# A change to a kernel

A Trainium2 kernel in raw Bass. Each change is traced through the code before it is run; then its result is given, and at the end why.

## The inputs

From the reference program:

~~~python
D_MODEL = 2048
BATCH = 1
SEQ = 256
DEPTH = 2
HEAD_DIM = 128
A_HEADS = 8
A_WIDTH = A_HEADS * HEAD_DIM
DILATED_BRANCHES = ((128, 1), (512, 4), (2048, 16))
A_QBLOCK = 128
B_WIDTH = D_MODEL - A_WIDTH
B_GROUP = 16
B_GROUPS = B_WIDTH // B_GROUP
B_STATE = 64
DT_MIN = 1e-3
DT_MAX = 1e-1
C_HEADS = D_MODEL // HEAD_DIM
C_WIDTH = C_HEADS * HEAD_DIM
GRID_W = 64
NA_ROWS_MAX = 8
NA_COLS = 16
T5_BUCKETS = 32
T5_MAX_DISTANCE = 1024
D_FF = 4 * D_MODEL
RMS_EPS = 1e-6
NEG_INF = -1e30
N_EVEN = (DEPTH + 1) // 2
N_ODD = DEPTH // 2
kernel_name = "hybrid_dilated_s5_neighbourhood_encoder"
_drawn_inputs = setup_inputs
def setup_inputs(seed: int = 0) -> dict:
    key = jax.random.key(seed)
    ks = jax.random.split(key, 22)
    f32 = jnp.float32
    nrm = lambda k, shape, sc: (jax.random.normal(k, shape, f32) * sc)
    lam_im_init = jnp.pi * jnp.arange(B_STATE, dtype=f32)
    return {
        "x": nrm(ks[0], (BATCH, SEQ, D_MODEL), 1.0),
        "t5_bias": nrm(ks[1], (T5_BUCKETS, A_HEADS), 0.5),
        "ab_w_in": nrm(ks[2], (N_EVEN, D_MODEL, 3 * A_WIDTH + B_WIDTH), D_MODEL ** -0.5),
        "ab_w_out": nrm(ks[3], (N_EVEN, A_WIDTH + B_WIDTH, D_MODEL), (A_WIDTH + B_WIDTH) ** -0.5),
        "s5_lam_re": -0.5 + nrm(ks[4], (N_EVEN, 2, B_GROUPS, B_STATE), 0.01),
        "s5_lam_im": lam_im_init + nrm(ks[5], (N_EVEN, 2, B_GROUPS, B_STATE), 0.01),
        "s5_log_step": jax.random.uniform(ks[6], (N_EVEN, 2, B_GROUPS), f32,
                                          minval=math.log(DT_MIN), maxval=math.log(DT_MAX)),
        "s5_b_re": nrm(ks[7], (N_EVEN, B_GROUPS, B_STATE, B_GROUP), (2 * B_GROUP) ** -0.5),
        "s5_b_im": nrm(ks[8], (N_EVEN, B_GROUPS, B_STATE, B_GROUP), (2 * B_GROUP) ** -0.5),
        "s5_c_re": nrm(ks[9], (N_EVEN, 2, B_GROUPS, B_GROUP, B_STATE), (2 * B_STATE) ** -0.5),
        "s5_c_im": nrm(ks[10], (N_EVEN, 2, B_GROUPS, B_GROUP, B_STATE), (2 * B_STATE) ** -0.5),
        "s5_d": nrm(ks[11], (N_EVEN, B_WIDTH), 1.0),
        "s5_w_glu": nrm(ks[12], (N_EVEN, B_WIDTH, B_WIDTH), B_WIDTH ** -0.5),
        "c_w_qkv": nrm(ks[13], (N_ODD, D_MODEL, 3 * C_WIDTH), D_MODEL ** -0.5),
        "c_w_out": nrm(ks[14], (N_ODD, C_WIDTH, D_MODEL), C_WIDTH ** -0.5),
        "c_rpb": nrm(ks[15], (N_ODD, C_HEADS, 2 * NA_ROWS_MAX - 1, 2 * NA_COLS - 1), 0.5),
        "norm_mix": 1.0 + nrm(ks[16], (DEPTH, D_MODEL), 0.02),
        "norm_mlp": 1.0 + nrm(ks[17], (DEPTH, D_MODEL), 0.02),
        "mlp_w1": nrm(ks[18], (DEPTH, D_MODEL, D_FF), D_MODEL ** -0.5),
        "mlp_w2": nrm(ks[19], (DEPTH, D_FF, D_MODEL), D_FF ** -0.5),
        "norm_final": 1.0 + nrm(ks[20], (D_MODEL,), 0.02),
    }
def setup_inputs(seed=0):
    import zlib
    import numpy as np
    out = dict(_drawn_inputs(seed))
    spreads = {}
    factors = {'s5_lam_re': 8.0,
     's5_b_re': 3.516,
     's5_b_im': 3.508,
     's5_c_re': 3.501,
     's5_c_im': 3.49,
     'norm_mix': 6.109,
     'norm_final': 2.842}
    for name, (base, spread) in spreads.items():
        noise = np.random.default_rng([zlib.crc32(name.encode()), seed]).standard_normal(out[name].shape)
        drawn = base * np.exp(spread * noise) if base else spread * noise
        out[name] = __import__('jax').numpy.asarray(drawn.astype(out[name].dtype))
    for name, factor in factors.items():
        out[name] = (out[name] * factor).astype(out[name].dtype)
    return out
~~~

## The kernel

This version passes the check below. Parts that the changes do not touch are left out, as marked.

~~~python
from contextlib import ExitStack
import numpy as np
import concourse.bass as bass
from concourse import mybir
F32 = mybir.dt.float32
F32R = mybir.dt.float32r
ALU = mybir.AluOpType
ACT = mybir.ActivationFunctionType
AX_X = mybir.AxisListType.X
P = 128
D = 2048
T = 256
# ... lines 13 to 17 left out
QUARTER = FF // 4
# ... lines 19 to 22 left out
NT = 8
LC = 4
NC = T // LC
NQ = 4
QP = NPAIR // NQ
# ... lines 28 to 30 left out
LAGS = 2 * LC - 1
# ... lines 32 to 38 left out
BLK = 256
SUBK = 4
# ... lines 41 to 44 left out
C3 = float(np.float32(TWO_PI - C1 - C2))
GELU_A = 0.044715
GELU_B = float(np.sqrt(2.0 / np.pi))
# ... lines 48 to 54 stand in the diff
J_QKV1 = J_MLP0 + 64
J_OUT1 = J_QKV1 + 24
J_MLP1 = J_OUT1 + 8
# ... lines 58 to 65 stand in the diff
RING = {("B", k): k for k in range(4)} | {("C", k): 4 + k for k in range(4)} | {("T5", 0): 8}
for _name in (("W", 0), ("W", 1), ("IN", 0), ("W", 2), ("IN", 1), ("W", 3), ("IN", 2), ("IN", 3)):
    for _b in range(4):
        RING[_name + (_b,)] = len(RING)
RING_ALL = len(RING)
LAM, ARG, POWERS = 2, 3, 54
# ... lines 72 to 79 stand in the diff
    return o[:, h, part, :] if isinstance(h, int) else o[:, bass.ds(h, 1), part, :].rearrange("p o t -> p (o t)")
def build(nc, ins, out):
    ctx = ExitStack()
    KB = 1024
    arena = (nc.sbuf_base + 31) // 32 * 32
    def at(name, shape, off, dt=F32):
        return nc.alloc_sbuf_tensor_at(name, shape, dt, offset=arena + int(off))
    with ctx:
        def sem(name):
            return ctx.enter_context(nc.semaphore(name))
        raw = at("raw", [P, 4, SUBK, BLK], 0)
        whl = at("whl", [P, 4, SUBK, 2, BLK], 16 * KB, F32R)
# ... lines 92 to 96 left out
        ysum = at("ysum", [P, 2, T], 98 * KB)
# ... lines 98 to 105 left out
        U0 = 102 * KB
# ... lines 107 to 109 left out
        tmpd = at("tmpd", [P, QG, LC, CH], U0 + 28 * KB)
        fa = at("fa", [P, 2, NG, LC, CH], U0 + 32 * KB)
# ... lines 112 to 118 left out
        ptab = at("ptab", [P, 2, 2, LC, NG], U0 + 42 * KB)
        aw = at("aw", [P, 2, LC, NG], U0 + 46 * KB)
        wst = at("wst", [P, 2, 2, QG, LC, CH], U0 + 48 * KB)
        prm = at("prm", [P, 16, NG], U0 + 60 * KB)
        qk_a = at("qk_a", [P, 2, HA, T], U0 + 64 * KB)
        unat = at("unat", [P, NT, LC, NC], U0 + 64 * KB)
        cn = at("cn", [P, CH, 2, NST], U0 + 72 * KB)
        v_a = at("v_a", [P, 2, HA * HD], U0 + 80 * KB)
        tmpf = at("tmpf", [P, QG, LC, CH], U0 + 80 * KB)
        af = at("af", [P, 2, LC, NG], U0 + 84 * KB)
# ... lines 129 to 131 left out
        mloc = at("mloc", [P, NPAIR, LC, CH], U0 + 88 * KB)
        ct = at("ct", [P, 2, NG, CH], U0 + 96 * KB)
        kst = at("kst", [P, NG // 4, LAGS, CH], U0 + 96 * KB)
        u = at("u", [P, NT, T], U0 + 96 * KB)
        a1 = at("a1", [P, NPAIR, 2, 2], U0 + 104 * KB)
        a2 = at("a2", [P, NPAIR, 2, 2], U0 + 104.5 * KB)
        em = at("em", [P, CH], U0 + 105 * KB)
        di = at("di", [P, CH], U0 + 105.125 * KB)
# ... lines 140 to 145 stand in the diff
        xin2 = [at("xin2a", [P, D], U0 + 88 * KB), at("xin2b", [P, D], U0 + 54 * KB)]
        rpbw = at("rpbw", [HC, 7, RPB_PAD], U0 + 92 * KB)
        ssum = at("ssum", [P, T], U0 + 84.75 * KB)
# ... lines 149 to 162 left out
        psum = ctx.enter_context(nc.psum_tensor("psum", [P, 8, 512], F32))
        t5_dram = nc.dram_tensor("t5_rel", [P * HA, 512], F32).ap()
        rpb_dram = nc.dram_tensor("rpb_pad", [GRID_W, HC, 7 * RPB_PAD], F32).ap()
        u_dram = nc.dram_tensor("u_rows", [HA * HD, LC * NC], F32).ap()
        y_dram = nc.dram_tensor("y_rows", [HA * HD, LC * NC], F32).ap()
        k_dram = nc.dram_tensor("k_rows", [NG, CH, LAGS * CH], F32).ap()
        raw_in = [sem(f"raw_in{s}") for s in range(4)]
# ... lines 170 to 178 left out
        hi_done = sem("hi_done")
        lo_done = sem("lo_done")
        xf_done = sem("xf_done")
        subs_used = sem("subs_used")
        half_done = sem("half_done")
        tiles_out = sem("tiles_out")
# ... lines 185 to 206 left out
        round_mm, y_back, y2_done = sem("round_mm"), sem("y_back"), sem("y2_done")
        y_out = sem("y_out")
        t5_ones, t5_rep = sem("t5_ones"), sem("t5_rep")
# ... lines 210 to 217 stand in the diff
        bias_masked = sem("bias_masked")
        qkv_scaled, qkv_hi, qkv_ready = sem("qkv_scaled"), sem("qkv_hi"), sem("qkv_ready")
# ... lines 220 to 229 left out
        def mlp_stream(layer, j0):
            w1, w2 = ins["mlp_w1"][layer], ins["mlp_w2"][layer]
            for qu in range(4):
                cols = slice(QUARTER * qu, QUARTER * (qu + 1))
                yield (j0 + 16 * qu, 8, w1[:, cols])
                yield (j0 + 16 * qu + 8, 8, w2[cols, :])
        STREAM = [(J_OUT0, 8, w_out0)]
# ... lines 237 to 240 left out
        def _(sp):
# ... lines 242 to 256 left out
            def raw_slot(n):
                if n >= 4:
                    if J_NAT0 <= (n - 4) // 4 < J_NAT1:
                        sp.wait_ge(subs_used, n - 3)
                    else:
                        sp.wait_ge(lo_done, split_subs(n - 3))
            def load_first(n):
# ... lines 264 to 267 left out
                sp.dma_start(raw[:, s], w.rearrange("(k p) n -> p k n", p=P)[:, SUBK * s:SUBK * (s + 1), c * BLK:(c + 1) * BLK]) \
                    .then_inc(raw_in[s], 16)
            def load_glu(g):
                raw_slot(4 * J_GLU + g)
                src = w_glu.rearrange("(k p) n -> p k n", p=P)[:, SUBK * (g % 2):SUBK * (g % 2 + 1), g // 2 * BLK:(g // 2 + 1) * BLK]
                sp.dma_start(raw[:, g % 4], src).then_inc(raw_in[g % 4], 16)
            def store_u(jb):
                sp.wait_ge(tiles_out, 2 * (jb + 1))
# ... lines 276 to 319 left out
            def load_x_again(tt):
                if tt == 0:
                    sp.wait_ge(round_mm, NROUND)
                else:
                    sp.wait_ge(gelu_out, NT)
# ... lines 325 to 362 left out
            for j0, n, w in STREAM:
                wk = w.rearrange("(k p) n -> p k n", p=P)
                if j0 == J_QKV1:
                    sp.wait_ge(rpb_out, 16 * 4)
                    with sp.Fori(0, n // 6) as i:
                        for p in range(24):
# ... lines 369 to 373 left out
                            sp.wait_ge(lo_done, i * 24 + split_subs(4 * j0 + p - 3))
                            src = wk[:, SUBK * s:SUBK * (s + 1),
                                     bass.ds(i * (2 * BLK) + (block % 3 * D + block // 3 * BLK), BLK)]
                            sp.dma_start(raw[:, s], src).then_inc(raw_in[s], 16)
# ... lines 378 to 380 left out
                    sp.dma_start(rpbw[:, :, 48:48 + RPB_COLS], ins["c_rpb"][0, :, 4:11, :]).then_inc(rpb_in, 16)
                if J_MLP0 <= j0 < J_QKV1 and (j0 - J_MLP0) % 16 == 8:
# ... lines 383 to 388 stand in the diff
                        sp.dma_start(raw[:, s], src).then_inc(raw_in[s], 16)
            for g in range(8):
# ... lines 391 to 395 left out
        def _(pool):
# ... lines 397 to 400 left out
            def norm_squares(n):
                for kt in range(KT):
# ... lines 403 to 409 left out
                    nc.gpsimd.tensor_tensor(ssum[:], ssum[:], sq[:], ALU.add).then_inc(ssum_done, 1)
# ... lines 411 to 418 left out
            re4, im4 = [ptab[:, k, 1, LC - 1].rearrange("p (q g) -> p q g", g=2) for k in range(2)]
# ... lines 420 to 427 left out
            for h in range(HC):
                pool.wait_ge(bias_in[h % 2], 32 * HA // 2 + 64 * (h // 2 + 1))
                nc.gpsimd.tensor_tensor(bias_c[:, h % 2], bias_c[:, h % 2], neg_c[:], ALU.add).then_inc(bias_masked, 1)
# ... lines 431 to 433 left out
        def _(a):
# ... lines 435 to 449 left out
            nc.scalar.activation(tok[:, 0:2], tok[:, 0:2], ACT.Sqrt, bias=eps_c, scale=1.0 / D).then_inc(tok_std, 1)
            a.wait_ge(par_step, ARG)
# ... lines 452 to 469 stand in the diff
                high(i, j0, jb, 3)
                if not last:
                    for s in range(3):
                        high(i, j0, jb + 1, s)
                take_halves(i, j0, jb)
            def residual_blocks(j0, n, gains, first=0):
                for b in range(first, 8):
# ... lines 477 to 481 left out
                    take_halves(0, j0 + b, 0)
            def input_high(n, gains, tiles):
                for kt in tiles:
                    a.wait_ge(x_ready, X_BEFORE[n] + kt + 1)
                    nc.scalar.activation(act[:, kt, 0, :], x[:, kt], ACT.Copy,
                                         scale=gcol[:, gains + kt:gains + kt + 1]).then_inc(act_hi, 1)
            def rms(n):
                a.wait_ge(norm_mm, n)
                nc.scalar.activation(rstd[:], psum[:, 7, 0:T], ACT.Sqrt, bias=eps_c, scale=1.0 / D).then_inc(norm_std, 1)
                if n == 2:
                    nc.scalar.activation(tok[:, 0:2], psum[:, 7, T:T + 2], ACT.Sqrt, bias=eps_c,
                                         scale=1.0 / D).then_inc(tok_std, 1)
            def mlp(n, j0, gains, next_gains=None):
# ... lines 495 to 499 left out
                take_halves(0, j0, 0)
# ... lines 501 to 504 left out
                if next_gains is None:
# ... lines 506 to 517 left out
            for kt in range(KT):
# ... lines 519 to 521 left out
                nc.scalar.activation(act[:, kt, 0, :], psum[:, 4 + kt // 2 % 4, kt % 2 * T:(kt % 2 + 1) * T], ACT.Copy,
                                     scale=gcol[:, kt:kt + 1]).then_inc(act_hi, 1)
# ... lines 524 to 530 left out
            def take_transposed(dst, n):
                nc.scalar.activation(dst, ring(n).rearrange("p (c i g) -> p c i g", c=4, i=2), ACT.Copy).then_inc(ring_ev, 1)
# ... lines 533 to 536 left out
            def take_t5():
                bank = ring(RING["T5", 0])
                nc.scalar.activation(t5sb[:], bank, ACT.Copy).then_inc(ring_ev, 1)
            def take_w(q, b):
                p = QP * q + 2 * b
                nc.scalar.activation(wv[:, p:p + 2].rearrange("p q i s -> p (q i s)"), ring(RING["W", q, b]),
                                     ACT.Copy).then_inc(ring_ev, 1)
            def take_in(q, b):
                p, bank = QP * q + 2 * b, ring(RING["IN", q, b])
                nc.scalar.activation(wv[0:NST, p:p + 2].rearrange("p q i s -> p (q i s)"), bank[0:NST], ACT.Copy)
                back = wv[NST:P, p:p + 2].rearrange("p q i (g s) -> p (q i g) s", g=2)
                nc.scalar.activation(back, bank[NST:P].rearrange("p (q s) -> p q s", s=NC)[:, :, ::-1], ACT.Copy).then_inc(ring_ev, 1)
            def power_tables():
                a.wait_ge(par_step, POWERS)
                fwd, bwd = slice(0, NST), slice(NST, P)
                nc.scalar.activation(aw[fwd], ptab[fwd, :, 1, ::-1], ACT.Copy).then_inc(aw_done, 1)
                nc.scalar.activation(aw[bwd], ptab[bwd, :, 1], ACT.Copy).then_inc(aw_done, 1)
                for k, sign in ((0, 1.0), (1, -1.0)):
                    nc.scalar.activation(af[fwd, k], ptab[fwd, k, 0], ACT.Copy, scale=sign).then_inc(af_done, 1)
                    nc.scalar.activation(af[bwd, k], ptab[bwd, k, 0, ::-1], ACT.Copy, scale=sign).then_inc(af_done, 1)
            def take_kernel(r):
# ... lines 558 to 560 left out
                nc.scalar.activation(dst[:, :, 0:LC - 1], bwd[:, :, 0:LC - 1], ACT.Copy).then_inc(k_ev, 1)
                nc.scalar.activation(dst[:, :, LC:LAGS], fwd[:, :, 1:LC], ACT.Copy).then_inc(k_ev, 1)
            def take_round(r):
# ... lines 564 to 569 left out
                nc.scalar.activation(y2[:, :, NC - 1:NC], fwd[:, :, NC - 1:NC], ACT.Copy).then_inc(y_back, 1)
                nc.scalar.activation(y2[:, :, 0:NC - 1], bwd[:, :, NC - 2::-1], ACT.Copy).then_inc(y_back, 1)
            def take_tiles(j):
                a.wait_ge(subs_used, 4 * (j + 1))
# ... lines 574 to 579 left out
                for n in range(2):
# ... lines 581 to 588 left out
                    nc.scalar.activation(dst, src, ACT.Copy).then_inc(tiles_out, 1)
# ... lines 590 to 635 left out
            def probs_high(hh, b, pt):
                a.wait_ge(pt_tr, hh + 1)
                if not (isinstance(hh, int) and hh < 2):
                    a.wait_ge(pv_mm, hh - 1)
                nc.scalar.activation(pt[:, b, :, 0, :], psum[:, 6 + b].rearrange("p (k t) -> p k t", k=2),
                                     ACT.Copy).then_inc(pt_hi, 1)
            def out_high(hh, b, dst):
                a.wait_ge(pv_mm, hh + 1)
                nc.scalar.activation(dst, psum[:, 6 + b, 0:T], ACT.Copy).then_inc(o_hi, 1)
            def probs_back(h):
# ... lines 646 to 648 left out
                nc.scalar.activation(pt_a[:, h % 2], psum[:, 6 + h % 2].rearrange("p (k t) -> p k t", k=2),
                                     ACT.Copy).then_inc(pt_ready, 1)
# ... lines 651 to 653 left out
            def scale_probs(h):
                a.wait_ge(inv_done, h + 1)
                for qt in range(2):
                    nc.scalar.activation(ss_a[:, h % 2, qt], ss_a[:, h % 2, qt], ACT.Copy,
                                         scale=stat[:, h % 2, 2, qt:qt + 1]).then_inc(prob_done, 1)
            def gelu_tanhs(t0):
                for t in (t0, t0 + 1):
                    a.wait_ge(gelu_in, t + 1)
# ... lines 662 to 671 stand in the diff
                if g in (1, 3):
                    take_tiles(J_HEADS + g // 2)
                for n in splits[:early]:
# ... lines 675 to 677 left out
                if g + 1 < HA:
                    exps(g + 1, (g + 1) % 2, ss_a, True)
                if g >= 1:
# ... lines 681 to 708 stand in the diff
                    a.wait_ge(x_tr, g + 1)
                    nc.scalar.activation(x[:, 2 * g:2 * g + 2].rearrange("p k t -> p (k t)"), psum[:, 4 + g % 4, :],
                                         ACT.Copy).then_inc(x_ready, 2)
                if s < 3:
                    high(0, J_OUT0, 1, s)
            take_halves(0, J_OUT0, 0)
            residual_blocks(J_OUT0, 1, 32, first=1)
# ... lines 716 to 721 left out
            def qkv_blocks(turn, first=False):
                t3 = turn * 3
                for jb in range(6):
# ... lines 725 to 740 left out
                    take_halves(t3, J_QKV1, jb)
# ... lines 742 to 756 left out
            nc.scalar.activation(tok[:, 0:2], psum[:, 3, 0:2], ACT.Sqrt, bias=eps_c, scale=1.0 / D).then_inc(tok_std, 1)
# ... lines 758 to 763 left out
        def _(v):
            def ts(dst, src, c0, c1, op0=ALU.mult, op1=ALU.add):
                return nc.vector.tensor_scalar(dst, src, c0, c1, op0, op1)
            def tt(dst, s0, s1, op):
                return nc.vector.tensor_tensor(dst, s0, s1, op)
            def stt(dst, s0, c, s1, op0, op1):
                return nc.vector.scalar_tensor_tensor(out=dst, in0=s0, scalar=c, in1=s1, op0=op0, op1=op1)
# ... lines 771 to 775 left out
            def scale(dst, src, c, op=ALU.mult):
# ... lines 777 to 793 left out
            def sines():
# ... lines 795 to 799 left out
                for c in (1.0 / 40320, -1.0 / 720, 1.0 / 24, -0.5):
                    par_link(stt(R[8], R[8], c, R[6], ALU.add, ALU.mult))
                par_link(scale(R[8], R[8], 1.0, ALU.add))
                for s_, c_, s2, c2 in ((7, 8, 11, 8), (11, 8, 13, 14)):
                    par_link(stt(R[s2], R[s_], 2.0, R[c_], ALU.mult, ALU.mult))
                    par_link(stt(R[12], R[s_], -2.0, R[s_], ALU.mult, ALU.mult))
                    par_link(scale(R[c2], R[12], 1.0, ALU.add))
            def roots():
# ... lines 808 to 810 left out
                par_link(tt(R[15], R[15], R[9], ALU.add))
# ... lines 812 to 815 left out
                par_link(stt(R[9], ar, 1.0, R[0], ALU.subtract, ALU.mult))
                par_link(tt(R[10], ai, R[1], ALU.mult))
                par_link(tt(R[9], R[9], R[10], ALU.add))
                par_link(tt(zr, R[9], R[15], ALU.mult))
                par_link(stt(R[9], ar, 1.0, R[1], ALU.subtract, ALU.mult))
                par_link(tt(R[10], ai, R[0], ALU.mult))
                par_link(tt(R[10], R[10], R[9], ALU.subtract))
                par_link(tt(zi, R[10], R[15], ALU.mult))
            def powers():
                def times(n, t0, t1):
                    xr, xi = ptab[:, 0, :, 0:n], ptab[:, 1, :, 0:n]
                    br, bi = [ptab[:, k, 1, n - 1].unsqueeze(1).unsqueeze(1).to_broadcast([P, 2, n, NG]) for k in range(2)]
                    par_link(tt(t0, xr, br, ALU.mult))
                    par_link(tt(t1, xi, bi, ALU.mult))
                    par_link(tt(ptab[:, 0, :, n:2 * n], t0, t1, ALU.subtract))
                    par_link(tt(t0, xr, bi, ALU.mult))
                    par_link(tt(t1, xi, br, ALU.mult))
                    par_link(tt(ptab[:, 1, :, n:2 * n], t0, t1, ALU.add))
                for n in (1, 2):
                    t0, t1 = [prm[:, 4 + 4 * k:4 + 4 * k + 2 * n].rearrange("p (k n) g -> p k n g", k=2) for k in range(2)]
                    times(n, t0, t1)
# ... lines 837 to 848 stand in the diff
                def evac(i, j0, jb):
                    for n in range(2):
                        tile_sum(i, j0, jb, n, dst_of(i, j0, jb, n))
                return evac
            def residual(x0):
                def evac(i, j0, jb):
                    v.wait_ge(x_ready, i * 4 + (x0 + 2 * jb))
                    for n in range(2):
                        tile_sum(i, j0, jb, n, ysum[:, n])
                    for n in range(2):
                        v.wait_ge(tiles_out, i * 4 + (tile0(j0 + jb) + n + 1))
                        dst = x[:, bass.ds(i * 4 + (2 * jb + n), 1), :].rearrange("p o t -> p (o t)")
                        tt(dst, dst, ysum[:, n], ALU.add).then_inc(x_ready, 1)
                return evac
            def squared_relu(h0):
                def evac(i, j0, jb):
# ... lines 865 to 867 left out
                    if not (isinstance(i, int) and i * 4 + h0 + 2 * jb == 0):
                        v.wait_ge(relu_sq, i * 4 + (h0 + 2 * jb))
                        v.wait_ge(hid_ready, i * 4 + (h0 + 2 * jb))
                    for n in range(2):
                        tile_sum(i, j0, jb, n, ysum[:, n])
                    for n in range(2):
                        v.wait_ge(tiles_out, i * 4 + (tile0(j0 + jb) + n + 1))
                        tt(hsq[:, n], ysum[:, n], rsq[:], ALU.mult).then_inc(relu_scaled, 1)
                    for n in range(2):
                        v.wait_ge(relu_scaled, at_[n])
                        stt(hsq[:, n], ysum[:, n], 0.0, hsq[:, n], ALU.max, ALU.mult).then_inc(relu_sq, 1)
# ... lines 879 to 881 left out
                    for n in range(2):
                        v.wait_ge(hid_hi, at_[n])
                        tt(dst(n, 1), hsq[:, n], dst(n, 0).bitcast(F32), ALU.subtract).then_inc(hid_ready, 1)
# ... lines 885 to 898 left out
            def input_low(n, gains, tiles):
                for kt in tiles:
                    v.wait_ge(act_hi, KT * n + kt + 1)
                    stt(act[:, kt, 1, :], x[:, kt], gcol[:, gains + kt:gains + kt + 1],
                        act[:, kt, 0, :].bitcast(F32), ALU.mult, ALU.subtract).then_inc(act_ready, 1)
# ... lines 904 to 941 left out
            for kt in range(KT):
                v.wait_ge(act_hi, 2 * (kt // 2 + 1))
                stt(act[:, kt, 1, :], psum[:, 4 + kt // 2 % 4, kt % 2 * T:(kt % 2 + 1) * T], gcol[:, kt:kt + 1],
                    act[:, kt, 0, :].bitcast(F32), ALU.mult, ALU.subtract).then_inc(act_ready, 1)
# ... lines 946 to 951 left out
            def in_weights(q, part):
# ... lines 953 to 964 left out
                tt(w, w, tmpd[:], ALU.add if part else ALU.subtract).then_inc(w_done, 1)
# ... lines 966 to 990 left out
            def scan(s):
                now = wv[:].rearrange("p q i (g s) -> p q i g s", g=2)
# ... lines 993 to 1002 left out
                tt(t1, t1, here, ALU.add).then_inc(scan_step, 1)
                v.wait_ge(scan_step, 4 * (s - 1) + 3)
                tt(here, t1, t2, ALU.add).then_inc(scan_step, 1)
            def kernel_diagonal(r):
# ... lines 1007 to 1013 left out
                tt(dst, dst, bwd[:, :, LC - 1], ALU.add).then_inc(k_mid, 1)
                v.wait_ge(k_mid, 3 * r + 2)
                tt(dst, dst, fwd[:, :, 0], ALU.add).then_inc(k_mid, 1)
            def round_sum(r):
                v.wait_ge(y_back, 2 * (r + 1))
                fwd = psum[:, 4 + 2 * (r % 2)].rearrange("p (q s) -> p q s", s=NC)
                tt(y2[:, :, 0:NC - 1], fwd[:, :, 0:NC - 1], y2[:, :, 0:NC - 1], ALU.add).then_inc(y2_done, 1)
# ... lines 1021 to 1039 left out
            def whole_input():
                v.wait_ge(subs_used, 4 * (J_NAT0 - 1) + 2)
                for m in range(4):
                    tiles = slice(SUBK * m, SUBK * (m + 1))
                    tt(xf[:, tiles], act[:, tiles, 0].bitcast(F32), act[:, tiles, 1].bitcast(F32), ALU.add).then_inc(xf_done, 1)
# ... lines 1045 to 1054 left out
            def scores(hh, b, ss, bias, masked):
# ... lines 1056 to 1060 left out
                if not (isinstance(hh, int) and hh < 2):
                    v.wait_ge(pt_tr, hh - 1)
                stt(ss[:, b].rearrange("p q t -> p (q t)"), psum[:, 4 + b, :], SCALE,
                    bias[:, b].rearrange("p q t -> p (q t)"), ALU.mult, ALU.add).then_inc(sc_sum, 1)
# ... lines 1065 to 1075 left out
            def probs_low(hh, b, pt):
                v.wait_ge(pt_hi, hh + (1 - HA))
                tt(pt[:, b, :, 1, :], psum[:, 6 + b].rearrange("p (k t) -> p k t", k=2),
                   pt[:, b, :, 0, :].bitcast(F32), ALU.subtract).then_inc(pt_ready, 1)
            def out_low(hh, b, dst, high_half):
                v.wait_ge(o_hi, hh + 1)
                tt(dst, psum[:, 6 + b, 0:T], high_half.bitcast(F32), ALU.subtract).then_inc(o_ready, 1)
            def gelu_inner(t):
# ... lines 1084 to 1086 left out
                tt(inner[:, t], u[:, t], u[:, t], ALU.mult).then_inc(gelu_square, 1)
                v.wait_ge(gelu_square, t + 1)
                stt(inner[:, t], inner[:, t], 1.0 / GELU_A, u[:, t], ALU.add, ALU.mult).then_inc(gelu_in, 1)
# ... lines 1090 to 1099 stand in the diff
            gelu_inner(1)
            for g in range(9):
                splits = HEAD_SPLITS[g]
# ... lines 1103 to 1113 left out
                    out_low(g - 1, (g - 1) % 2, o_s[:, g - 1, 1, :], o_s[:, g - 1, 0, :])
                if g < 3:
                    gelu_end(2 * g)
# ... lines 1117 to 1143 stand in the diff
                evac = squared_relu(h0)
                low(0, j0, 0, 3)
                input_low(n, gains, (KT - 2, KT - 1))
# ... lines 1147 to 1151 left out
                for qu in range(4):
# ... lines 1153 to 1159 left out
                    elif next_gains is None:
# ... lines 1161 to 1164 left out
            def split_store(turn, jb):
# ... lines 1166 to 1169 left out
                if not (isinstance(turn, int) and jb == 0):
                    v.wait_ge(qkv_ready, turn * 12 + 2 * jb)
                for n in range(2):
                    tile_sum(t3, J_QKV1, jb, n, ysum[:, n])
                for n in range(2):
                    v.wait_ge(tiles_out, t3 * 4 + (tile0(J_QKV1 + jb) + n + 1))
                    if kind == 2:
                        scaled = nc.vector.tensor_scalar(ysum[:, n], ysum[:, n], tok[:, 2 + n:3 + n], None, ALU.mult)
                    else:
                        scaled = tt(ysum[:, n], ysum[:, n], rstd[:], ALU.mult)
                    scaled.then_inc(qkv_scaled, 1)
                for n in range(2):
                    v.wait_ge(qkv_scaled, at_[n])
                    nc.vector.tensor_copy(dst(n, 0), ysum[:, n]).then_inc(qkv_hi, 1)
                for n in range(2):
                    v.wait_ge(qkv_hi, at_[n])
                    tt(dst(n, 1), ysum[:, n], dst(n, 0).bitcast(F32), ALU.subtract).then_inc(qkv_ready, 1)
# ... lines 1187 to 1239 left out
        def _(pe):
# ... lines 1241 to 1256 left out
            def norm(n):
# ... lines 1258 to 1260 left out
                        pe.matmul(psum[:, 7, T + tt_:T + tt_ + 1], ssum[:, tt_ * P:(tt_ + 1) * P], ones[:, 0:1],
                                  start=True, stop=True)
# ... lines 1263 to 1269 stand in the diff
                native = isinstance(i, int) and J_NAT0 <= j0 + jb < J_NAT1
                if native:
                    pe.wait_ge(raw_in[s], 16 * (j0 + jb + 1))
                    if j0 + jb == J_NAT0:
                        pe.wait_ge(xf_done, s + 1)
                else:
                    pe.wait_ge(lo_done, i * 8 + split_subs(4 * (j0 + jb) + s + 1))
                for k in range(SUBK):
                    kt = SUBK * s + k
                    if native:
                        for n in range(2):
                            cols = slice(n * P, (n + 1) * P)
                            w, m = (xf[:, kt, cols], raw[:, s, k, :]) if token_major else (raw[:, s, k, cols], xf[:, kt])
                            last = pe.matmul(psum[:, banks + n, 0:T], w, m, start=(kt == 0), stop=(kt == KT - 1),
                                             skip_group_check=True)
                        continue
                    ready(kt)
                    first, final = kt == 0, kt == KT - 1
                    tile = operand(kt)
# ... lines 1289 to 1305 stand in the diff
                                last = pe.matmul(bank[:, 0:T], w, m, start=(first and c == 0), stop=(final and c == 2),
                                                 skip_group_check=True)
                            continue
                        pe.matmul(bank, *big, start=first, stop=False, skip_group_check=True)
                        last = pe.matmul(bank[:, 0:T], *little, start=False, stop=final, skip_group_check=True)
                last.then_inc(subs_used, 1)
# ... lines 1312 to 1342 left out
            def by_group(natural, n, loaded):
                bank = ring(n)
# ... lines 1345 to 1356 left out
            def t5_table():
                bank = ring(RING["T5", 0])
                pe.wait_ge(t5_in, 32)
                pe.wait_ge(t5_rep, 1)
                pe.matmul(psum[:, bank, :], t5rep[:], onehot[:], start=True, stop=True).then_inc(ring_tr, 1)
            def transpose_w(q, b):
                bank = ring(RING["W", q, b])
# ... lines 1364 to 1370 left out
            def chunk_inputs(q, b):
                bank = ring(RING["IN", q, b])
# ... lines 1373 to 1419 left out
            def chunk_outputs(r):
# ... lines 1421 to 1427 left out
                for pp in range(RP):
                    p, first, final = RP * r + pp, pp == 0, pp == RP - 1
                    for g in range(2):
                        pe.matmul(psum[NST * g:NST * (g + 1), fwd, NC * pp:NC * (pp + 1)],
                                  mloc[:, p].rearrange("p j c -> p (j c)"), u2[:, p, g], start=first, stop=False,
                                  skip_group_check=True)
                    for i in range(2):
                        for g in range(2):
                            pe.matmul(psum[NST * g:NST * (g + 1), fwd, NC * pp + 1:NC * (pp + 1)],
                                      fa[0:NST, i, 2 * p + g].rearrange("p j c -> p (j c)"),
                                      wv[0:NST, p, i, NC * g:NC * (g + 1) - 1], start=False, stop=(final and i == 1),
                                      skip_group_check=True)
# ... lines 1440 to 1453 left out
            def scores(hh, b, q, k):
                if not (isinstance(hh, int) and hh < 2):
# ... lines 1456 to 1460 left out
            def transposes(hh, b, ss):
                pe.wait_ge(prob_done, hh * 2 + 2)
                if not (isinstance(hh, int) and hh < 2):
# ... lines 1464 to 1474 left out
            def scores_a(h):
                pe.wait_ge(tiles_out, 2 * J_V)
                if h >= 2:
                    pe.wait_ge(sc_sum, h - 1)
                for qt in range(2):
                    last = pe.matmul(psum[:, 4 + h % 2, qt * T:(qt + 1) * T], qk_a[:, 0, h, qt * P:(qt + 1) * P],
                                     qk_a[:, 1, h], start=True, stop=True, skip_group_check=True)
                last.then_inc(sc_mm, 1)
            def output_a(h):
                pe.wait_ge(tiles_out, 2 * (J_V + h // 2 + 1))
                pe.wait_ge(pt_ready, h + 1)
                for kt in range(2):
                    last = pe.matmul(psum[:, 6 + h % 2, 0:T], v_a[:, kt, h * HD:(h + 1) * HD], pt_a[:, h % 2, kt],
                                     start=(kt == 0), stop=(kt == 1), skip_group_check=True)
                last.then_inc(pv_mm, 1)
# ... lines 1490 to 1509 stand in the diff
            v_sub(0)
            pe.wait_ge(y2_done, NROUND)
            scores_a(0)
            for g in range(HA):
                for n in HEAD_SUBS[g]:
                    if n < 4 * J_GLU:
                        v_sub(n - 4 * J_HEADS)
                    else:
                        glu_sub(n - 4 * J_GLU)
# ... lines 1519 to 1541 left out
            block_mm(0, J_OUT0, 0, from_heads_and_gate, merged, between=x_again)
            block_mm(0, J_OUT0, 1, from_heads_and_gate, nothing)
            with pe.Fori(1, 4) as i:
                block_mm(i, J_OUT0, 0, from_heads_and_gate, nothing)
# ... lines 1546 to 1602 left out
            for g in range(8):
                q4, tt_ = g // 2, g % 2
                pe.wait_ge(final_done, 4 * q4 + 4)
                if g == 4:
                    pe.wait_ge(tiles_out, tile0(J_END))
# ... lines 1608 to 1618 left out
def shape_constants():
# ... lines 1620 to 1630 left out
    big = 8 + (np.log(nf / np.float32(8)) / np.float32(np.log(1024 / 8)) * np.float32(8)).astype(np.int32)
# ... lines 1632 to 1651 left out
~~~

## The check

Each version is built for the chip and then run in the instruction-level simulator with its race detector on. The run must end, and the outputs must be finite and agree with the reference within bounds. A version can fail by a data race, a semaphore race, a deadlock, NaN or inf, wrong values, a read of memory that it has not written, or a refusal by the build. The simulator fills memory that was never written with NaN and refuses most reads of bytes that still belong to an earlier tile.

## Change 1, to the kernel above

~~~diff
--- before.py
+++ after.py
@@ -48,7 +48,7 @@
 J_U = 0
 J_Q, J_K, J_V = 4, 8, 12
 J_HEADS = 14
-J_NAT0, J_NAT1 = 8, 16
+J_NAT0, J_NAT1 = 8, 18
 J_GLU = 16
 J_OUT0 = J_GLU + 2
 J_MLP0 = J_OUT0 + 8
@@ -58,8 +58,6 @@
 J_END = J_MLP1 + 64
 def tile0(j):
     return 2 * j + 2 * min(max(j - J_GLU, 0), 2)
-def whl_slot(j, s):
-    return s if j < J_NAT1 else (s + 2) % 4
 def split_subs(n):
     return n - min(max(n - 4 * J_NAT0, 0), 4 * (J_NAT1 - J_NAT0))
 X_BEFORE = [0, 16, 80, 96, 160]
@@ -72,8 +70,7 @@
 FA_ALL = 12
 SCAN_SLOTS = [(j, s) for j in range(6, 13) for s in range(4)][3:]
 SCAN_FIRST = {slot: 1 + k * (NC - 1) // len(SCAN_SLOTS) for k, slot in enumerate(SCAN_SLOTS + [None])}
-HEAD_SPLITS = [(), (), (4 * J_GLU,), (4 * J_GLU + 1, 4 * J_GLU + 2, 4 * J_GLU + 3)]
-HEAD_SPLITS += [(4 * J_GLU + 2 * g + 4, 4 * J_GLU + 2 * g + 5) for g in range(3)] + [(4 * J_GLU + 10,), ()]
+HEAD_SPLITS = [()] * 7 + [(4 * J_OUT0, 4 * J_OUT0 + 1), (4 * J_OUT0 + 2,)]
 HEAD_SUBS = [(4 * J_HEADS + 2 * g + 1, 4 * J_HEADS + 2 * g + 2) for g in range(3)] + [(4 * J_HEADS + 7,)]
 HEAD_SUBS += [(4 * J_GLU + 2 * g, 4 * J_GLU + 2 * g + 1) for g in range(4)] + [()]
 def at_head(o, h, part):
@@ -140,6 +137,7 @@
         ss_a = at("ss_a", [P, 2, 2, T], U0)
         bias_a = at("bias_a", [P, 2, 2, T], U0 + 4 * KB)
         pt_a = at("pt_a", [P, 2, 2, T], U0 + 12 * KB)
+        gated = at("gated", [P, NT, T], U0 + 20 * KB)
         o_s = at("o_s", [P, HA, 2, T], U0 + 38 * KB, F32R)
         inner = at("inner", [P, NT, T], U0 + 54 * KB)
         o_b = at("o_b", [P, NT, 2, T], U0 + 64 * KB, F32R)
@@ -210,8 +208,7 @@
         y_in = [sem(f"y_in{r}") for r in range(NROUND)]
         x2_in = sem("x2_in")
         gelu_square, gelu_in, gelu_tanh, gelu_out = sem("gelu_square"), sem("gelu_in"), sem("gelu_tanh"), sem("gelu_out")
-        y_hi, y_split = sem("y_hi"), sem("y_split")
-        glu_tanh, glu_out = sem("glu_tanh"), sem("glu_out")
+        glu_out = sem("glu_out")
         ob_hi, ob_ready = sem("ob_hi"), sem("ob_ready")
         mask_in = sem("mask_in")
         bias_in = [sem("bias_in0"), sem("bias_in1")]
@@ -383,6 +380,8 @@
                     store_rpb((j0 - J_MLP0) // 16)
                 with sp.Fori(0, n // 2) as i:
                     for p in range(8):
+                        if j0 == J_OUT0 and p < 4:
+                            sp.wait_ge(subs_used, 4 * J_OUT0 + p - 3)
                         sp.wait_ge(lo_done, i * 8 + split_subs(4 * j0 + p - 3))
                         s = p % 4
                         src = wk[:, SUBK * s:SUBK * (s + 1), bass.ds(i * (2 * BLK) + p // 4 * BLK, BLK)]
@@ -452,18 +451,18 @@
             nc.scalar.activation(prm[:, 3], prm[:, 3], ACT.Exp).then_inc(par_exp, 1)
             def high(i, j0, jb, s):
                 a.wait_ge(raw_in[s], i * 32 + 16 * (j0 + jb + 1))
-                if j0 + jb == J_NAT1 and s >= 2:
-                    a.wait_ge(subs_used, 4 * J_NAT1)
+                if isinstance(i, int) and j0 + 2 * i + jb == J_NAT1:
+                    a.wait_ge(subs_used, 4 * J_GLU)
                 elif not (isinstance(i, int) and j0 + 2 * i + jb == 0):
                     a.wait_ge(subs_used, i * 8 + (4 * (j0 + jb) + s - 3))
-                nc.scalar.activation(whl[:, whl_slot(j0 + jb, s), :, 0, :], raw[:, s], ACT.Copy).then_inc(hi_done, 1)
-            def take_halves(i, j0, jb, glu_group=None):
-                banks = 2 * ((j0 + jb) % 2 if glu_group is None else glu_group)
-                done = 4 * (j0 + jb) + (4 if glu_group is None else 2 * glu_group + 2)
-                t = tile0(j0 + jb) + (0 if glu_group is None else 2 * glu_group)
+                nc.scalar.activation(whl[:, s, :, 0, :], raw[:, s], ACT.Copy).then_inc(hi_done, 1)
+            def take_halves(i, j0, jb):
+                banks = 2 * ((j0 + jb) % 2)
+                done = 4 * (j0 + jb) + 4
+                t = tile0(j0 + jb)
                 a.wait_ge(subs_used, i * 8 + done)
                 for n in range(2):
-                    if t + n >= 2 * J_GLU + 2:
+                    if t + n >= tile0(J_OUT0) + 2:
                         a.wait_ge(tiles_out, i * 4 + (t + n - 1))
                     nc.scalar.activation(half[:, n], psum[:, banks + n, T:2 * T], ACT.Copy).then_inc(half_done, 1)
             def block_step(i, j0, jb, last=False):
@@ -662,10 +661,6 @@
                     nc.scalar.activation(inner[:, t], inner[:, t], ACT.Tanh, scale=GELU_A * GELU_B).then_inc(gelu_tanh, 1)
             scale_probs(0)
             gelu_tanhs(0)
-            def y_high(t0):
-                for t in (t0, t0 + 1):
-                    a.wait_ge(gelu_out, t + 1)
-                    nc.scalar.activation(act[:, NT + t, 0, :], u[:, t], ACT.Copy, scale=0.5).then_inc(y_hi, 1)
             for g in range(9):
                 splits = HEAD_SPLITS[g]
                 early = len(splits) // 2
@@ -681,28 +676,24 @@
                     out_high(g - 1, (g - 1) % 2, o_s[:, g - 1, 0, :])
                 if g + 1 < HA:
                     scale_probs(g + 1)
-                if 1 <= g <= 3:
-                    y_high(2 * g - 2)
                 if g < 3:
                     gelu_tanhs(2 * g + 2)
-                if g == 3:
-                    y_high(6)
                 for n in splits[early:]:
                     high(0, n // 4, 0, n % 4)
-                m = 2 * (g - 4)
-                if 4 <= g < 8:
-                    take_halves(0, J_GLU + m // 4, 0, glu_group=m // 2 % 2)
                 if g + 2 < HA:
                     a.wait_ge(sc_sum, g + 1)
                     load_bias_a(g + 2)
                 if 4 <= g < 8:
+                    m = 2 * (g - 4)
+                    a.wait_ge(subs_used, 4 * J_GLU + m + 2)
                     for f in (m, m + 1):
-                        a.wait_ge(tiles_out, tile0(J_GLU) + f + 1)
-                        nc.scalar.activation(ysum[:, f % 2], ysum[:, f % 2], ACT.Tanh, scale=0.5).then_inc(glu_tanh, 1)
+                        if f >= 2:
+                            a.wait_ge(glu_out, f - 1)
+                        nc.scalar.activation(ysum[:, f % 2], psum[:, f % 4, 0:T], ACT.Tanh, scale=0.25).then_inc(tiles_out, 1)
             for f in range(NT):
                 a.wait_ge(glu_out, f + 1)
                 nc.scalar.activation(o_b[:, f, 0, :].rearrange("p (i j) -> p j i", j=LC),
-                                     u[:, f].rearrange("p (j i) -> p j i", j=LC), ACT.Copy, scale=0.25).then_inc(ob_hi, 1)
+                                     gated[:, f].rearrange("p (j i) -> p j i", j=LC), ACT.Copy, scale=0.25).then_inc(ob_hi, 1)
             high(0, J_OUT0, 0, 3)
             for s in range(4):
                 for g in (2 * s, 2 * s + 1):
@@ -837,12 +828,11 @@
                 assert par_chain[0] == POWERS, par_chain[0]
             def low(i, j0, jb, s):
                 v.wait_ge(hi_done, i * 8 + split_subs(4 * (j0 + jb) + s + 1))
-                slot = whl_slot(j0 + jb, s)
-                tt(whl[:, slot, :, 1, :], raw[:, s], whl[:, slot, :, 0, :].bitcast(F32), ALU.subtract).then_inc(lo_done, 1)
-            def tile_sum(i, j0, jb, n, dst, glu_group=None):
-                banks = 2 * ((j0 + jb) % 2 if glu_group is None else glu_group)
-                t = tile0(j0 + jb) + (0 if glu_group is None else 2 * glu_group)
-                v.wait_ge(half_done, i * 4 + (t + n + 1 - 2 * J_GLU))
+                tt(whl[:, s, :, 1, :], raw[:, s], whl[:, s, :, 0, :].bitcast(F32), ALU.subtract).then_inc(lo_done, 1)
+            def tile_sum(i, j0, jb, n, dst):
+                banks = 2 * ((j0 + jb) % 2)
+                t = tile0(j0 + jb)
+                v.wait_ge(half_done, i * 4 + (t + n + 1 - tile0(J_OUT0)))
                 tt(dst, psum[:, banks + n, 0:T], half[:, n], ALU.add).then_inc(tiles_out, 1)
                 return i * 4 + (t + n + 1)
             def store(dst_of):
@@ -1090,10 +1080,6 @@
             def gelu_end(t):
                 v.wait_ge(gelu_tanh, t + 1)
                 stt(u[:, t], inner[:, t], 1.0, u[:, t], ALU.add, ALU.mult).then_inc(gelu_out, 1)
-            def gelu_low(t):
-                v.wait_ge(y_hi, t + 1)
-                stt(act[:, NT + t, 1, :], u[:, t], 0.5, act[:, NT + t, 0, :].bitcast(F32), ALU.mult, ALU.subtract) \
-                    .then_inc(y_split, 1)
             scores(0, 0, ss_a, bias_a, False)
             inverse_sums(0, 0)
             gelu_inner(0)
@@ -1117,27 +1103,16 @@
                     gelu_end(2 * g + 1)
                     gelu_inner(2 * g + 2)
                     gelu_inner(2 * g + 3)
-                if 1 <= g <= 3:
-                    gelu_low(2 * g - 2)
-                    gelu_low(2 * g - 1)
-                if g == 3:
-                    gelu_low(6)
-                    gelu_low(7)
                 for n in splits[early:]:
                     low(0, n // 4, 0, n % 4)
                 if 4 <= g < 8:
-                    if m:
-                        v.wait_ge(glu_out, m)
-                    for n in range(2):
-                        tile_sum(0, J_GLU + m // 4, 0, n, ysum[:, n], glu_group=m // 2 % 2)
-                if 4 <= g < 8:
                     for f in (m, m + 1):
-                        v.wait_ge(glu_tanh, f + 1)
-                        stt(u[:, f], ysum[:, f % 2], 1.0, u[:, f], ALU.add, ALU.mult).then_inc(glu_out, 1)
+                        v.wait_ge(tiles_out, tile0(J_GLU) + f + 1)
+                        stt(gated[:, f], ysum[:, f % 2], 1.0, u[:, f], ALU.add, ALU.mult).then_inc(glu_out, 1)
             for f in range(NT):
                 v.wait_ge(ob_hi, f + 1)
                 now = [o_b[:, f, k, :].rearrange("p (i j) -> p j i", j=LC) for k in range(2)]
-                stt(now[1], u[:, f].rearrange("p (j i) -> p j i", j=LC), 0.25, now[0].bitcast(F32), ALU.mult, ALU.subtract) \
+                stt(now[1], gated[:, f].rearrange("p (j i) -> p j i", j=LC), 0.25, now[0].bitcast(F32), ALU.mult, ALU.subtract) \
                     .then_inc(ob_ready, 1)
             residual_blocks(J_OUT0, 16, 1, 32)
             def mlp(n, j0, gains, x0, h0, next_gains=None):
@@ -1263,7 +1238,6 @@
                 pe.matmul(psum[:, 7, 0:T], ones[:], ssum[:], start=True, stop=True).then_inc(norm_mm, 1)
             def sub_mm(i, j0, jb, s, operand, ready, token_major=False, joined=False):
                 banks = 2 * ((j0 + jb) % 2)
-                slot = whl_slot(j0 + jb, s)
                 t = tile0(j0 + jb)
                 if s == 0 and t >= 4:
                     pe.wait_ge(tiles_out, i * 4 + (t - 2))
@@ -1289,17 +1263,17 @@
                     for n in range(2):
                         cols = slice(n * P, (n + 1) * P)
                         if token_major:
-                            w_hi, w_all = whl[:, slot, k, 0, :], whl[:, slot, k, :, :].rearrange("p h t -> p (h t)")
+                            w_hi, w_all = whl[:, s, k, 0, :], whl[:, s, k, :, :].rearrange("p h t -> p (h t)")
                             big = (tile[:, 0, cols], w_all)
                             little = (tile[:, 1, cols], w_hi)
                         else:
-                            big = (whl[:, slot, k, 0, cols], tile.rearrange("p h t -> p (h t)"))
-                            little = (whl[:, slot, k, 1, cols], tile[:, 0, :])
+                            big = (whl[:, s, k, 0, cols], tile.rearrange("p h t -> p (h t)"))
+                            little = (whl[:, s, k, 1, cols], tile[:, 0, :])
                         bank = psum[:, banks + n]
                         if joined:
                             w, m = big
                             if token_major:
-                                parts = ((w, whl[:, slot, k, 0, :]), (w, whl[:, slot, k, 1, :]), little)
+                                parts = ((w, whl[:, s, k, 0, :]), (w, whl[:, s, k, 1, :]), little)
                             else:
                                 parts = ((w, tile[:, 0, :]), (w, tile[:, 1, :]), little)
                             for c, (w, m) in enumerate(parts):
@@ -1490,20 +1464,15 @@
             def glu_sub(m):
                 jb, s = m // 4, m % 4
                 half_block = s // 2
-                slot = whl_slot(J_GLU + jb, s)
                 if m >= 4 and s % 2 == 0:
                     pe.wait_ge(tiles_out, tile0(J_GLU + jb) + 2 * half_block - 2)
-                pe.wait_ge(lo_done, split_subs(4 * J_GLU + m + 1))
+                pe.wait_ge(raw_in[s], 16 * (J_GLU + jb + 1))
                 for k in range(SUBK):
                     kt = SUBK * (s % 2) + k
-                    pe.wait_ge(y_split, kt + 1)
+                    pe.wait_ge(gelu_out, kt + 1)
                     for n in range(2):
-                        cols = slice(n * P, (n + 1) * P)
-                        bank = psum[:, 2 * half_block + n]
-                        pe.matmul(bank, whl[:, slot, k, 0, cols], act[:, NT + kt].rearrange("p h t -> p (h t)"),
-                                  start=(kt == 0), stop=False, skip_group_check=True)
-                        last = pe.matmul(bank[:, 0:T], whl[:, slot, k, 1, cols], act[:, NT + kt, 0, :],
-                                         start=False, stop=(kt == NT - 1), skip_group_check=True)
+                        last = pe.matmul(psum[:, 2 * half_block + n, 0:T], raw[:, s, k, n * P:(n + 1) * P], u[:, kt],
+                                         start=(kt == 0), stop=(kt == NT - 1), skip_group_check=True)
                 last.then_inc(subs_used, 1)
             def v_sub(k):
                 sub_mm(0, J_HEADS + k // 4, 0, k % 4, from_act, nothing, token_major=True, joined=True)
~~~

### Trace

1. Hunks in order.
- `J_NAT1` 16 → 18: GLU blocks 16, 17 become native; `split_subs` now skips subs 32..71.
- `whl_slot` removed; the slot is `s`.
- `HEAD_SPLITS`: subs 72, 73 at g=7, sub 74 at g=8.
- New `gated` [P, 8, 256] fp32 at U0+20 KB, 8 KB long.
- Semaphores `y_hi`, `y_split`, `glu_tanh` removed.
- SP: new `subs_used` wait in the J_OUT0 stream loop.
- `high`: new first branch on `subs_used`; `take_halves`: no GLU group, threshold `tile0(J_OUT0) + 2`.
- `y_high` and the GLU `take_halves` removed; Tanh reads `psum[:, f % 4, 0:T]`, writes `ysum`, increments `tiles_out`, scale 0.25.
- `o_b` high half reads `gated`.
- `low`, `tile_sum`: slot `s`, `half_done` offset `tile0(J_OUT0)`.
- `gelu_low` removed; the gate writes `gated`, waiting on `tiles_out`; `o_b` low half reads `gated`.
- PE: `sub_mm` uses `s`; `glu_sub` multiplies `raw` by `u`, waiting on `raw_in` and `gelu_out`.

2. Constants. J_OUT0 = 18, tile0(16) = 32, tile0(17) = 36, tile0(18) = 40. `split_subs(72)` = 32, `split_subs(73)` = 33. Blocks 0..7 give 32 lows, so sub 72 raises `hi_done` and `lo_done` to 33, the value `low` and `sub_mm` ask for at s=0. With the GLU gone from `take_halves`, tile 40 is its first call: `tile_sum` waits `half_done >= 40 + 0 + 1 - 40 = 1`. The guard on `half[:, n]` starts at tile 42 with `tiles_out >= 41`, the sum of tile 40. These counts agree.

3. Can a GLU load overwrite `raw` in use? `load_glu(g)` calls `raw_slot(64 + g)`. For g=0, (60)//4 = 15; for g=4, 16; for g=7, 16. All lie in [8, 18), so the wait is `subs_used >= n - 3`: 61 for g=0, 65 for g=4 (sub 64, the last reader of slot 0), 68 for g=7. Each value names the previous user of the slot. `glu_sub` waits `raw_in[s] >= 16 * 17` for jb=0 and `16 * 18` for jb=1, one load per slot per block.

4. The stream loop at J_OUT0. Trip i=0: p=0..3 wait `subs_used >=` 69..72, the GLU subs 68..71 that read slots 0..3; the `lo_done` wait is 32, already met. p=4 waits `split_subs(73)` = 33, the low of sub 72. Trip i=1, p=0: 8 + 32 = 40, the low of sub 79; slot 0 needs sub 76, value 37. The wait is stricter than needed. Does it block? The low of sub 79 needs the load of p=7 in trip 0, already issued, and `high` needs `subs_used >= 76`, which needs only block 18. p=1..3 also wait 40, against needs of 38, 39, 40. p=4 waits 41. Trip 3, p=3: 24 + 32 = 56, the low of sub 95, slot 3 of block 23. No cycle forms. How ACT orders block 19 inside `residual_blocks` is partly left out.

5. `high` for block 18 waits `subs_used >= 64`, covering every PE read of `whl` by blocks up to 7 and the V subs. Do other tensors share those bytes? The allocations at lines 92 to 105 are left out. For block 19, `high(0, J_OUT0, 1, s)` waits 73 + s, the sub of block 18 in slot s. Could sub 72's high at g=7 deadlock? Its load needs `subs_used >= 69`; `glu_sub(4)` needs `tiles_out >= 34`, given by ACT at g=4. Sub 74 at g=8 needs 71; `glu_sub(6)` needs `tiles_out >= 36`, given at g=5. Both come earlier on ACT.

6. PSUM banks 0..3 in `glu_sub`. m=0,1 accumulate kt 0..7 into banks 0,1; m=2,3 into banks 2,3; m=4,5 into 0,1 after `tiles_out >= 34`; m=6,7 into 2,3 after 36. ACT at g=4 waits `subs_used >= 66` and reads banks 0,1 (f=0,1), raising `tiles_out` to 33, 34; g=5 waits 68, banks 2,3, to 36; g=7 waits 72, to 40. Block 18 waits `tiles_out >= 38` (f=5) before banks 0,1. Are the V tiles out before m=0 and m=2? `take_tiles(14)` and `take_tiles(15)` give 30 and 32. `output_a(h)` waits `2 * (J_V + h // 2 + 1)`: 30 for h=4, 32 for h=6, while m=0 is issued at g=4 and m=2 at g=5. The PE order at lines 1519 to 1541 is left out. ACT runs `take_tiles(15)` at g=3, and `glu_sub` kt=0 waits only `gelu_out >= 1`. The old wait `y_split >= 1` followed `y_high(0)` at g=1, after `take_tiles(14)`. Now `gelu_end(0)` runs at DVE g=0. Bank 0 at m=0 must be ordered by scores or transposes waits: `transposes` waits `prob_done`, and `scale_probs(2)` follows `take_tiles(14)` on ACT at g=1; `scale_probs(4)` follows `take_tiles(15)` at g=3. PE passing head 2 before g=4 and head 4 before g=5 closes it; the placement is unprinted.

7. Operands and values. `raw` and `u` are both F32 in SBUF, as in the native branch; the output is 256 fp32 columns in one bank. `u` holds (tanh + 1) · u = 2y, so the product is 2z and tanh(0.25 · 2z) = tanh(z/2). `gated` = 2σ · 2y, scaled by 0.25. The arithmetic is preserved. `u` is no longer overwritten, so later GLU subs read intact data.

8. `ysum` and `gated`. ACT writes `ysum[:, f % 2]` after `glu_out >= f - 1`, the DVE read for f-2. DVE reads after `tiles_out >= 33 + f`. ACT reads `gated[:, f]` after `glu_out >= f + 1`; the DVE low half waits `ob_hi`, which follows that. `gated` spans U0+20..28 KB: `pt_a` ends at 16 KB, `tmpd` starts at 28 KB. Lines 107 to 109 and 112 to 118 are left out, so an S5 tensor there cannot be tested; those are consumed before `y2_done`, far earlier.

9. Is `tiles_out` still incremented in one order? Now ACT raises it 33..40 and DVE continues from 41. DVE's first `tile_sum` waits `half_done >= 1`, from `take_halves`, after ACT's Tanh instructions in queue order; DVE itself has already waited `tiles_out >= 40` at f=7, which closes it.

10. Removed waits. DVE's `tile_sum` wait on `glu_out` is replaced on ACT. `xin2b` still waits `gelu_out >= NT`. `o_b` at U0+64..80 KB overlaps `qk_a`, written after `glu_out`, which follows `subs_used >= 66`; ACT writes it after the g loop, whose exps follow all scores. One chain weakens: DVE's gate write and `u` read stay behind `tiles_out`, and `gelu_end(6)`, `gelu_end(7)` sit in lines left out.

11. Weighing. No printed line shows a certain fault. The possible ones are, first, `glu_sub(0)` writing banks 0,1 after losing the `y_split` chain, and second, `gated` or `whl` sharing bytes with unprinted tensors. The riskiest new access is the matmul into bank 0; `pe.wait_ge(prob_done, hh * 2 + 2)` in `transposes` should order it behind `take_tiles`. The forecast is a pass.

Verdict before the run: it passes the check (chance of passing: 66 in 100).

### Result

The version passed the check. It also gave the right result on a Trainium2 chip.

## Why change 1 passed

A near version failed with a data race:

~~~text
RaceCondition: Single-core race (core 0)
WRITE(raw_49) without proper synchronization with prior op READ(raw_49) which is PE instruction #1877, but this WRITE is only synchronized with PE instructions through #1868. The current op is SDMA packets on HWDGE queue of SP (qSPDynamicHW) engines 0,1,2,3,4,5,6,7,8,9,10,11,12,13,14,15 (#179 on engine 0).
Prior Instruction I-11694 :  PE Matmult wait:S[gelu_out]>=1 out=[dt.float32@psum_set:[[4096, 128], [1, 256]]] in=[dt.float32@u_90_set:[[2048, 128], [1, 256]], dt.float32@raw_49_set:[[4096, 128], [1, 128]]] start_tensor_calc=True stop_tensor_calc=False tile_size=(128, 128) tile_position=(0, 0) 
[cut]
~~~

From that version to this one:

~~~diff
--- before.py
+++ after.py
@@ -381,4 +381,6 @@
                 with sp.Fori(0, n // 2) as i:
                     for p in range(8):
+                        if j0 == J_OUT0 and p < 4:
+                            sp.wait_ge(subs_used, 4 * J_OUT0 + p - 3)
                         sp.wait_ge(lo_done, i * 8 + split_subs(4 * j0 + p - 3))
                         s = p % 4
~~~

The weak point is the reuse of the four `raw` slots where the `J_OUT0` stream follows the GLU. With `J_NAT1` at 18, `glu_sub` feeds `raw[:, s, k, n * P:(n + 1) * P]` straight to TensorE, and `split_subs` skips subs 32..71. The stream's wait `lo_done >= i * 8 + split_subs(4 * j0 + p - 3)` is therefore 32 for p=0..3 of trip 0, a value reached by the lows of blocks 0..7. It says nothing about the GLU matmuls.

The rule comes from the code: a load into a slot must wait for the slot's last reader, which for a native block is TensorE, counted by `subs_used`. The added `sp.wait_ge(subs_used, 4 * J_OUT0 + p - 3)` asks for 69..72, the increments of subs 68..71 that read slots 0..3. The increment sits on the last matmul of each sub, and the Trainium skill, "PSUM — Partial Sum Buffer", states that matmuls complete in program order.

The near version lacks this wait. Its message shows an SP DMA writing `raw_49` unordered against a matmul that reads `raw_49` and `u_90` and waits on `gelu_out >= 1` with `start_tensor_calc=True`: a kt=0 matmul of `glu_sub`. It is likely m=4 on slot 0 against the load of sub 72. That version on a chip: not run.

The trace in hindsight. The forecast was right. Step 4 decided it: it matched `subs_used` 69..72 to subs 68..71 and saw that `lo_done` 32 was already met. Step 11 ranked bank 0 as riskiest instead of this load.

Step 5 is false in "every PE read of `whl` by blocks up to 7 and the V subs": blocks 14 and 15 are native and read `raw` and `xf`. Step 10 holds in placing `gelu_end(6)` and `gelu_end(7)` in left-out lines: the printed calls cover t=0..5, and `glu_sub` waits for `gelu_out >= 8` at kt=7. Steps 4, 5, 6 and 8 rested partly on left-out lines; the pass settles for the check the bank order before `glu_sub(0)` and the overlap of `gated` and `whl`.

To carry over. When a block stops being split and TensorE reads the staging buffer directly, evaluate the wait of the next loads into those slots with real numbers: a counter that skips the block no longer orders them, and the wait must be one that proves the reading matmul complete, as the one on `subs_used` does here.
